# A change to a kernel

A Trainium2 kernel in Tile. Each change is traced through the code before it is run; then its result is given, and at the end why.

## The inputs

From the reference program:

~~~python
D_MODEL = 2048
BATCH = 1
SEQ = 256
DEPTH = 1
N_META = 16
CHUNK = 64
MIX_WIDTH = D_MODEL
GLA_WIDTH = MIX_WIDTH // 2
POOL_WIDTH = MIX_WIDTH - GLA_WIDTH
GLA_HEADS = 4
GLA_DV = GLA_WIDTH // GLA_HEADS
GLA_DK = GLA_DV // 2
GLA_KW = GLA_HEADS * GLA_DK
GATE_RANK = 16
GATE_TAU = 16.0
POOL_WINDOWS = (2, 4, 8, 16)
POOL_GROUPS = len(POOL_WINDOWS)
POOL_GC = POOL_WIDTH // POOL_GROUPS
D_FF = 4 * D_MODEL
EPS = 1e-6
SPLIT_POINTS = (
    GLA_KW,
    2 * GLA_KW,
    2 * GLA_KW + GLA_WIDTH,
    2 * GLA_KW + 2 * GLA_WIDTH,
    2 * GLA_KW + 2 * GLA_WIDTH + GATE_RANK,
)
D_IN = 2 * GLA_KW + 2 * GLA_WIDTH + GATE_RANK + POOL_WIDTH
kernel_name = "hybrid_gla_multiscale_pool_meta"
_drawn_inputs = setup_inputs
def setup_inputs(seed: int = 0) -> dict:
    key = jax.random.key(seed)
    ks = jax.random.split(key, 16)
    f32 = jnp.float32
    nrm = lambda k, shape, s: jax.random.normal(k, shape, f32) * s
    return {
        "x": nrm(ks[0], (BATCH, SEQ, D_MODEL), 1.0),
        "meta_tokens": nrm(ks[1], (N_META, D_MODEL), 1.0),
        "norm1_w": 1.0 + nrm(ks[2], (DEPTH, D_MODEL), 0.02),
        "w_in": nrm(ks[3], (DEPTH, D_MODEL, D_IN), D_MODEL ** -0.5),
        "gate_w2": nrm(ks[4], (DEPTH, GATE_RANK, GLA_KW), GATE_RANK ** -0.5),
        "gate_b": nrm(ks[5], (DEPTH, GLA_KW), 0.1),
        "gla_norm_w": 1.0 + nrm(ks[6], (DEPTH, GLA_DV), 0.02),
        "pool_w": nrm(ks[7], (DEPTH, POOL_GROUPS, POOL_GC, POOL_GC), POOL_GC ** -0.5),
        "pool_scale": 1.0 + nrm(ks[8], (DEPTH, POOL_WIDTH), 0.1),
        "w_out": nrm(ks[9], (DEPTH, MIX_WIDTH, D_MODEL), MIX_WIDTH ** -0.5),
        "norm2_w": 1.0 + nrm(ks[10], (DEPTH, D_MODEL), 0.02),
        "mlp_w1": nrm(ks[11], (DEPTH, D_MODEL, D_FF), D_MODEL ** -0.5),
        "mlp_w2": nrm(ks[12], (DEPTH, D_FF, D_MODEL), D_FF ** -0.5),
        "final_norm_w": 1.0 + nrm(ks[13], (D_MODEL,), 0.02),
    }
def setup_inputs(seed=0):
    import zlib
    import numpy as np
    out = dict(_drawn_inputs(seed))
    spreads = {}
    factors = {'norm1_w': 3.012,
     'gate_b': 3.486,
     'gla_norm_w': 20.308,
     'norm2_w': 10.806,
     'final_norm_w': 21.343,
     'pool_scale': 3.202}
    for name, (base, spread) in spreads.items():
        noise = np.random.default_rng([zlib.crc32(name.encode()), seed]).standard_normal(out[name].shape)
        drawn = base * np.exp(spread * noise) if base else spread * noise
        out[name] = __import__('jax').numpy.asarray(drawn.astype(out[name].dtype))
    for name, factor in factors.items():
        out[name] = (out[name] * factor).astype(out[name].dtype)
    return out
~~~

## The kernel

This version passes the check below.

~~~python
from contextlib import ExitStack
import concourse.bass as bass
import concourse.tile as tile
from concourse import mybir
from concourse._compat import with_exitstack
F32 = mybir.dt.float32
F32R = mybir.dt.float32r
I32 = mybir.dt.int32
AF = mybir.ActivationFunctionType
ALU = mybir.AluOpType
PSUM = bass.MemoryType.PSUM
P = 128
D = 2048
KD = D // P
S = 256
NT = S // P
META = 16
L = META + S
H = 4
DK = 128
DV = 256
RANK = 16
FF = 4 * D
GROUPS = 8
EPS = 1e-6
MAGIC = 0x5F3759DF
C_TRI, C_AFH, C_AFT, C_AFM, C_ID, C_ONE, C_MASK = 0, 128, 192, 320, 336, 464, 592
N_TRI, N_CONST = 336, 720
@with_exitstack
def hybrid_gla_pool_kernel(
    ctx: ExitStack,
    tc: tile.TileContext,
    wts: bass.AP,
    xT: bass.AP,
    x: bass.AP,
    meta: bass.AP,
    w_glr: bass.AP,
    gate_w2: bass.AP,
    rows: bass.AP,
    cols: bass.AP,
    pool_w: bass.AP,
    const: bass.AP,
    out: bass.AP,
):
    nc = tc.nc
    act, dve, pe = nc.scalar, nc.vector, nc.tensor
    cp = ctx.enter_context(tc.tile_pool(name="cp", bufs=1))
    big = ctx.enter_context(tc.tile_pool(name="big", bufs=1))
    mp = ctx.enter_context(tc.tile_pool(name="mp", bufs=4))
    rawp = ctx.enter_context(tc.tile_pool(name="rawp", bufs=3))
    hip = ctx.enter_context(tc.tile_pool(name="hip", bufs=4))
    lop = ctx.enter_context(tc.tile_pool(name="lop", bufs=4))
    accp = ctx.enter_context(tc.tile_pool(name="accp", bufs=4, space=PSUM))
    gpp = ctx.enter_context(tc.tile_pool(name="gpp", bufs=4, space=PSUM))
    gt = ctx.enter_context(tc.tile_pool(name="gt", bufs=4))
    gstack = ctx.enter_context(ExitStack())
    gq = gstack.enter_context(tc.tile_pool(name="gq", bufs=1))
    def acc():
        return accp.tile([P, 512], F32, tag="acc", name="acc")
    def gp():
        return gpp.tile([P, 512], F32, tag="gp", name="gp")
    def split(raw, hi, lo):
        act.copy(out=hi, in_=raw)
        dve.tensor_tensor(out=lo, in0=raw, in1=hi.bitcast(F32), op=ALU.subtract)
    side = []
    def idle():
        pass
    def run_side(n=1):
        for _ in range(min(n, len(side))):
            side.pop(0)()
    def raw_chunk(ci, parts=1):
        raw = rawp.tile([P, 2048], F32, tag="raw", name="raw")
        n = 2048 // parts
        for i in range(parts):
            nc.sync.dma_start(out=raw[:, i * n : (i + 1) * n], in_=wts[ci, :, i * n : (i + 1) * n])
        return raw
    def halves(raw):
        res = []
        for hf in range(2):
            hi = hip.tile([P, 1024], F32R, tag="hi", name="hi")
            lo = lop.tile([P, 1024], F32R, tag="lo", name="lo")
            split(raw[:, hf * 1024 : (hf + 1) * 1024], hi, lo)
            res.append((hi, lo))
        return res
    cst = cp.tile([P, N_CONST], F32, name="cst")
    ident = cst[:, C_ID : C_ID + P]
    col = cp.tile([P, 24], F32, name="col")
    n2, psc = col[:, 0:16], col[:, 16:24]
    one = cp.tile([P, 1], F32, name="one")
    dve.memset(one, 1.0)
    warm = cp.tile([P, 512], mybir.dt.bfloat16, name="warm")
    dve.memset(warm, 1.0)
    ps = gp()
    for _ in range(9):
        pe.matmul(ps, warm[:, :P], warm, start=True, stop=True)
    warm = cp.tile([P, 1], F32, name="warm1")
    act.activation(warm, one, AF.Exp)
    u_hi = big.tile([P, KD, L], F32R, tag="u_hi", name="u_hi")
    u_lo = big.tile([P, KD, L], F32R, tag="u_lo", name="u_lo")
    def load_x(k0, n):
        st = mp.tile([P, 4, L + 1], F32, tag="m", name="xTs")
        nc.sync.dma_start(out=st[:, :n], in_=xT[:, k0 : k0 + n, :])
        return st
    def make_u(k, st):
        w = st[:, L : L + 1]
        act.activation(u_hi[:, k, :], st[:, :L], AF.Copy, scale=w)
        dve.scalar_tensor_tensor(
            out=u_lo[:, k, :], in0=st[:, :L], scalar=w,
            in1=u_hi[:, k, :].bitcast(F32), op0=ALU.mult, op1=ALU.subtract,
        )
    early = gq.tile([P, 768], F32, tag="gw0", name="early")
    glr_raw, gb = early[:, 512:], early[:, :512]
    g2 = gq.tile([48, 512], F32, tag="gw1", name="g2")
    gnw = gq.tile([P, DV], F32, name="gnw")
    def rsqrt(dst, ssq, n, parts, w):
        v = cp.tile([P, w], F32, tag="rs_v", name="rs_v", bufs=2)[:parts]
        a = cp.tile([P, w], F32, tag="rs_a", name="rs_a", bufs=2)[:parts]
        dve.tensor_scalar(out=v, in0=ssq, scalar1=1.0 / n, scalar2=EPS, op0=ALU.mult, op1=ALU.add)
        dve.tensor_scalar(
            out=dst.bitcast(I32), in0=v.bitcast(I32), scalar1=-0.5, scalar2=float(MAGIC),
            op0=ALU.mult, op1=ALU.add,
        )
        for _ in range(3):
            dve.tensor_tensor(out=a, in0=v, in1=dst, op=ALU.mult)
            dve.scalar_tensor_tensor(out=a, in0=a, scalar=-0.5, in1=dst, op0=ALU.mult, op1=ALU.mult)
            dve.scalar_tensor_tensor(out=dst, in0=a, scalar=1.5, in1=dst, op0=ALU.add, op1=ALU.mult)
    ssq1 = cp.tile([P, 3], F32, name="ssq1")
    dve.memset(ssq1, 1.0)
    rstd = cp.tile([P, 3], F32, name="rstd")
    rbc = cp.tile([P, L], F32, name="rbc")
    def rms1():
        for t in range(3):
            n = P if t < 2 else META
            xn = mp.tile([P, D], F32, tag="m", name="xn")
            nc.sync.dma_start(out=xn[:n], in_=x[:, t, :] if t < 2 else meta)
            act.activation(xn[:n], xn[:n], AF.Square, accum_out=ssq1[:n, t : t + 1])
    def rms1_end():
        rsqrt(rstd, ssq1, D, P, 3)
    def rms1_rows():
        ps = gp()
        for t in range(3):
            n = P if t < 2 else META
            o = META + t * P if t < 2 else 0
            dg = gt.tile([P, P], F32, tag="sm", name="dg")
            dve.tensor_scalar(
                out=dg[:n, :n], in0=ident[:n, :n], scalar1=rstd[:n, t : t + 1], scalar2=None, op0=ALU.mult
            )
            pe.matmul(ps[:, o : o + n], cst[:n, C_ONE : C_ONE + P], dg[:n, :n], start=True, stop=True)
        dve.tensor_copy(out=rbc, in_=ps[:, :L])
    def ws_strip(raws, lo_t, side=None):
        n = L - lo_t
        ps = [acc(), acc()]
        for c, raw in enumerate(raws):
            if callable(raw):
                raw = raw()
            for hf, (hi, lo) in enumerate(halves(raw)):
                for j in range(4):
                    k = c * 8 + hf * 4 + j
                    for m in range(2):
                        o = ps[m][:, :n]
                        cs = slice(j * 256 + m * P, j * 256 + (m + 1) * P)
                        pe.matmul(o, hi[:, cs], u_hi[:, k, lo_t:L], start=k == 0, stop=False)
                        pe.matmul(o, hi[:, cs], u_lo[:, k, lo_t:L], start=False, stop=False)
                        pe.matmul(o, lo[:, cs], u_hi[:, k, lo_t:L], start=False, stop=k == KD - 1)
                run_side()
        return [p[:, :n] for p in ps]
    def as_chunk(ps, ci, a_hi, a_lo, off, ks, k0, first, last):
        hs = halves(raw_chunk(ci))
        for j in range(4):
            hi, lo = hs[j // 2]
            cs = slice((j % 2) * 512, (j % 2 + 1) * 512)
            k = k0 + j
            for t in range(NT):
                ts = slice(off + t * P, off + (t + 1) * P)
                st, sp = first and j == 0, last and j == 3
                pe.matmul(ps[t], a_hi[:, k, ts], hi[:, cs], start=st, stop=False)
                pe.matmul(ps[t], a_hi[:, k, ts], lo[:, cs], start=False, stop=False)
                pe.matmul(ps[t], a_lo[:, k, ts], hi[:, cs], start=False, stop=sp)
            if j % 2:
                run_side()
    kp = [acc() for _ in range(H)]
    for c in range(4):
        raw = rawp.tile([P, 2048], F32, tag="raw", name="raw")
        xs = {}
        if c == 0:
            steps = ((0, 1), (1, 1), (2, 2))
        else:
            steps = ((0, 4),)
        for o, n in steps:
            st = load_x(4 * c + o, n)
            for j in range(n):
                xs[o + j] = st[:, j]
            nc.sync.dma_start(
                out=raw[:, o * 512 : (o + n) * 512], in_=wts[c, :, o * 512 : (o + n) * 512]
            )
        w = []
        for hf in range(2):
            hi = hip.tile([P, 1024], F32R, tag="hi", name="hi")
            lo = lop.tile([P, 1024], F32R, tag="lo", name="lo")
            for j in (2 * hf, 2 * hf + 1):
                make_u(4 * c + j, xs[j])
                cs = slice((j % 2) * 512, (j % 2 + 1) * 512)
                split(raw[:, j * 512 : (j + 1) * 512], hi[:, cs], lo[:, cs])
            w.append((hi, lo))
        for jj in ((0,), (1,), (2, 3)) if c == 0 else ((0, 1), (2, 3)) if c < 3 else ((0, 1, 2, 3),):
            for m in range(H):
                for j in jj:
                    k = 4 * c + j
                    hi, lo = w[j // 2]
                    o = kp[m][:, :L]
                    cs = slice((j % 2) * 512 + m * P, (j % 2) * 512 + (m + 1) * P)
                    pe.matmul(o, hi[:, cs], u_hi[:, k, :], start=k == 0, stop=False)
                    pe.matmul(o, hi[:, cs], u_lo[:, k, :], start=False, stop=False)
                    pe.matmul(o, lo[:, cs], u_hi[:, k, :], start=False, stop=k == KD - 1)
    ci = 4
    nc.sync.dma_start(out=glr_raw, in_=w_glr)
    nc.sync.dma_start(out=cst, in_=const)
    nc.sync.dma_start(out=col, in_=cols)
    nc.sync.dma_start(out=g2, in_=gate_w2)
    nc.sync.dma_start(out=gb, in_=rows[:, 0:512].partition_broadcast(P))
    nc.sync.dma_start(out=gnw, in_=rows[:, 512:768].partition_broadcast(P))
    kT = [gq.tile([P, L], F32, name=f"kT{h}") for h in range(H)]
    for m in range(H):
        if m % 2:
            dve.tensor_copy(out=kT[m], in_=kp[m][:, :L])
        else:
            act.copy(out=kT[m], in_=kp[m][:, :L])
    def norm_k():
        for m in range(H):
            dve.tensor_tensor(out=kT[m], in0=kT[m], in1=rbc, op=ALU.mult)
    def norm_k_late():
        rms1_rows()
        norm_k()
    cr = gq.tile([P, N_TRI], F32R, name="cr")
    act.copy(out=cr, in_=cst[:, :N_TRI])
    side += [rms1, idle, idle, rms1_end, idle, norm_k_late]
    def ws_next(lo_t=0):
        nonlocal ci
        a, b = ci, ci + 1
        ci += 2
        return ws_strip([lambda: raw_chunk(a), lambda: raw_chunk(b)], lo_t)
    gl = gq.tile([P, KD, 48], F32R, tag="vn2", name="gl")
    glr_v = glr_raw.rearrange("p (k c) -> p k c", c=RANK)
    dve.memset(gl.bitcast(F32), 0.0)
    act.copy(out=gl[:, :, 0:16], in_=glr_v)
    dve.tensor_tensor(
        out=gl[:, :, 32:48], in0=glr_v, in1=gl[:, :, 0:16].bitcast(F32), op=ALU.subtract
    )
    ps = acc()
    for k in range(KD):
        pe.matmul(ps[:48, :L], gl[:, k, :], u_hi[:, k, :], start=k == 0, stop=False)
        pe.matmul(ps[:48, :L], gl[:, k, :], u_lo[:, k, :], start=False, stop=k == KD - 1)
    glrT = gq.tile([48, L], F32, name="glrT")
    act.copy(out=glrT, in_=ps[:48, :L])
    lgs = []
    def log_gates():
        lg, l_hi, l_lo = (mp.tile([P, 3, 512], d, tag="m", name="lg") for d in (F32, F32R, F32R))
        lgs.extend((l_hi, l_lo))
        g = mp.tile([P, 3, 512], F32, tag="m", name="g")
        dve.memset(g[:, 2], 0.0)
        for t in (2, 0, 1):
            n = P if t < 2 else META
            o = META + t * P if t < 2 else 0
            ps = gp()
            pe.matmul(ps[:n], glrT[:, o : o + n], g2, start=True, stop=True)
            dve.scalar_tensor_tensor(
                out=g[:n, t], in0=ps[:n], scalar=rstd[:n, t : t + 1], in1=gb[:n], op0=ALU.mult, op1=ALU.add
            )
        act.activation(lg, g, AF.Abs)
        act.activation(lg, lg, AF.Exp, scale=-1.0)
        act.activation(lg, lg, AF.Ln, bias=1.0)
        dve.scalar_tensor_tensor(out=lg, in0=g, scalar=0.0, in1=lg, op0=ALU.min, op1=ALU.subtract)
        split(lg, l_hi, l_lo)
    eG = [gq.tile([P, S], F32, name=f"eG{h}") for h in range(H)]
    ki = [gq.tile([P, S], F32, name=f"ki{h}") for h in range(H)]
    ke = [gq.tile([P, L], F32, name=f"ke{h}") for h in range(H)]
    ken = [gq.tile([P, 2 * DK], F32, name=f"ken{h}") for h in range(H)]
    dtot = gq.tile([P, H], F32, name="dtot")
    def gates(h, t):
        hs = slice(h * DK, (h + 1) * DK)
        ps = gp()
        if t < 2:
            n = 320 if t == 0 else 192
            r = cr[:, C_TRI : C_TRI + n]
            for i in range(2):
                pe.matmul(ps[:, :n], lgs[i][:, t, hs], r, start=i == 0, stop=i == 1)
            ts = slice(t * P, (t + 1) * P)
            act.activation(eG[h][:, ts], ps[:, 0:128], AF.Exp)
            act.activation(ki[h][:, ts], ps[:, 0:128], AF.Exp, scale=-1.0)
            act.activation(ke[h][:, 144 + 64 * t : 208 + 64 * t], ps[:, 128:192], AF.Exp)
            if t == 0:
                act.activation(ke[h][:, 16:144], ps[:, 192:320], AF.Exp)
        else:
            r = cr[:META, C_AFM : C_AFM + META]
            for i in range(2):
                pe.matmul(ps[:, :META], lgs[i][:META, 2, hs], r, start=i == 0, stop=i == 1)
            act.activation(ke[h][:, :META], ps[:, :META], AF.Exp)
            dve.tensor_tensor(out=ki[h], in0=kT[h][:, META:], in1=ki[h], op=ALU.mult)
            dve.tensor_tensor(out=ke[h][:, :144], in0=kT[h][:, :144], in1=ke[h][:, :144], op=ALU.mult)
            kv = ke[h][:, 144:].rearrange("p (t c) -> p t c", t=2)
            dve.tensor_tensor(
                out=kv, in0=kT[h][:, META:].rearrange("p (t c) -> p t c", t=2)[:, :, :64], in1=kv, op=ALU.mult
            )
            dve.tensor_tensor(
                out=dtot[:, h : h + 1], in0=eG[h][:, 63:64], in1=eG[h][:, 127:128], op=ALU.mult
            )
    def k_natural(h):
        ps = gp()
        pe.transpose(ps[:, :P], ke[h][:, META : META + P], ident)
        pe.transpose(ps[:META, P : 2 * P], ke[h][:, :META], ident)
        act.copy(out=ken[h][:, :P], in_=ps[:, :P])
        act.copy(out=ken[h][:META, P : 2 * P], in_=ps[:META, P : 2 * P])
    side += [log_gates, idle, idle]
    for h in range(H):
        for t in range(3):
            side.append(lambda h=h, t=t: gates(h, t))
    for h in range(H):
        side.append(lambda h=h: k_natural(h))
    vn = [gq.tile([P if t < 2 else META, H * DV], F32, tag=f"vn{t}", name=f"vn{t}") for t in range(3)]
    def values(i, p):
        vT = gt.tile([P, 544], F32, tag="tmp", name="vT")
        for m in range(2):
            dve.tensor_copy(out=vT[:, m * L : (m + 1) * L], in_=p[m])
        def back():
            for t in range(3):
                n = P if t < 2 else META
                o = META + t * P if t < 2 else 0
                ps = gp()
                for m in range(2):
                    pe.transpose(ps[:n, m * P : (m + 1) * P], vT[:, m * L + o : m * L + o + n], ident)
                act.activation(
                    vn[t][:, i * 256 : (i + 1) * 256], ps[:n, :256], AF.Copy, scale=rstd[:n, t : t + 1]
                )
        side.insert(0, back)
    for i in range(4):
        values(i, ws_next())
    qd = [gq.tile([P, S], F32, name=f"qd{h}") for h in range(H)]
    qi = [gq.tile([P, S], F32, name=f"qi{h}") for h in range(H)]
    st = mp.tile([P, H, 2, DV], F32, tag="m", name="st")
    sc = [gq.tile([P, S], F32, name=f"sc{h}") for h in range(H)]
    gw = [gq.tile([P, H * DV], F32, tag=f"gw{t}", name=f"gw{t}") for t in range(2)]
    ssqo = cp.tile([P, 2 * H], F32, name="ssqo")
    rso = cp.tile([P, 2 * H], F32, name="rso")
    def evac_q(h, p):
        dve.tensor_tensor(out=qd[h], in0=p, in1=rbc[:, META:], op=ALU.mult)
        dve.scalar_tensor_tensor(
            out=qd[h], in0=qd[h], scalar=float(DK) ** -0.5, in1=eG[h], op0=ALU.mult, op1=ALU.mult
        )
        qv, iv = (q[h].rearrange("p (t c) -> p t c", t=2) for q in (qd, qi))
        act.copy(out=iv[:, :, :64], in_=qv[:, :, :64])
        for t in range(2):
            dve.tensor_scalar(
                out=iv[:, t, 64:], in0=qv[:, t, 64:], scalar1=eG[h][:, t * P + 63 : t * P + 64],
                scalar2=None, op0=ALU.mult,
            )
    def states(h):
        vs = slice(h * DV, (h + 1) * DV)
        ps = gp()
        pe.matmul(ps[:, :DV], ken[h][:META, P : 2 * P], vn[2][:, vs], start=True, stop=True)
        act.copy(out=st[:, h, 0], in_=ps[:, :DV])
        ps = gp()
        pe.matmul(ps[:, :DV], ken[h][:, :P], vn[0][:, vs], start=True, stop=True)
        dve.scalar_tensor_tensor(
            out=st[:, h, 1], in0=st[:, h, 0], scalar=dtot[:, h : h + 1],
            in1=ps[:, :DV], op0=ALU.mult, op1=ALU.add,
        )
    def scores(h):
        ps = gp()
        dve.memset(sc[h], 0.0)
        for t in range(2):
            ts = slice(t * P, (t + 1) * P)
            pe.matmul(ps[:, ts], ki[h][:, ts], qd[h][:, ts], start=True, stop=True)
            pe.matmul(
                ps[:64, 256 + 64 * t : 320 + 64 * t], ke[h][:, 144 + 64 * t : 208 + 64 * t],
                qd[h][:, t * P + 64 : (t + 1) * P], start=True, stop=True,
            )
        for t in range(2):
            ts = slice(t * P, (t + 1) * P)
            dve.copy_predicated(
                out=sc[h][:, ts], mask=cst[:, C_MASK : C_MASK + P].bitcast(I32), data=ps[:, ts]
            )
        act.copy(
            out=sc[h][:64].rearrange("p (t c) -> p t c", t=2)[:, :, 64:],
            in_=ps[:64, 256:384].rearrange("p (t c) -> p t c", t=2),
        )
    def output(h, t):
        vs = slice(h * DV, (h + 1) * DV)
        ts = slice(t * P, (t + 1) * P)
        ps = gp()
        pe.matmul(ps[:, :DV], qi[h][:, ts], st[:, h, t], start=True, stop=False)
        pe.matmul(ps[:, :DV], sc[h][:, ts], vn[t][:, vs], start=False, stop=True)
        i = t * H + h
        junk = gt.tile([P, 544], F32, tag="tmp", name="junk")[:, :DV]
        act.activation(junk, ps[:, :DV], AF.Square, accum_out=ssqo[:, i : i + 1])
        dve.tensor_tensor(out=gw[t][:, vs], in0=ps[:, :DV], in1=gw[t][:, vs], op=ALU.mult)
    def evac_r(s, ps):
        for t in range(2):
            g = gw[t][:, s * 512 : (s + 1) * 512]
            act.activation(g, ps[t], AF.Silu, scale=rstd[:, t : t + 1])
            for h in range(2):
                dve.tensor_tensor(
                    out=g[:, h * DV : (h + 1) * DV], in0=g[:, h * DV : (h + 1) * DV], in1=gnw, op=ALU.mult
                )
    for i in range(2):
        p = ws_next(META)
        for m in range(2):
            evac_q(2 * i + m, p[m])
            side.append(lambda h=2 * i + m: states(h))
            side.append(lambda h=2 * i + m: scores(h))
    def evac_hl(hi, lo, ps):
        act.copy(out=hi, in_=ps)
        dve.tensor_tensor(out=lo, in0=ps, in1=hi.bitcast(F32), op=ALU.subtract)
    for s in range(2):
        rp = [acc(), acc()]
        for c in range(4):
            as_chunk(rp, ci, u_hi, u_lo, META, 4, 4 * c, c == 0, c == 3)
            ci += 1
        evac_r(s, rp)
        for h in (2 * s, 2 * s + 1):
            for t in range(2):
                side.append(lambda h=h, t=t: output(h, t))
    mg = []
    def gla_norm(t):
        rsqrt(rso[:, t * H : (t + 1) * H], ssqo[:, t * H : (t + 1) * H], DV, P, H)
        for h in range(H):
            vs = slice(h * DV, (h + 1) * DV)
            dve.tensor_scalar(
                out=gw[t][:, vs], in0=gw[t][:, vs], scalar1=rso[:, t * H + h : t * H + h + 1],
                scalar2=None, op0=ALU.mult,
            )
    def gla_T(t, b):
        if not mg:
            mg.append(mp.tile([P, 8, S], F32R, tag="m", name="mg_hi"))
            mg.append(mp.tile([P, 8, S], F32R, tag="m", name="mg_lo"))
        ps = gp()
        for j in range(4):
            k = b * 4 + j
            pe.transpose(ps[:, j * P : (j + 1) * P], gw[t][:, k * P : (k + 1) * P], ident)
        pv = ps.rearrange("p (j c) -> p j c", c=P)
        ts = slice(t * P, (t + 1) * P)
        evac_hl(mg[0][:, 4 * b : 4 * b + 4, ts], mg[1][:, 4 * b : 4 * b + 4, ts], pv)
    for t in range(2):
        side.append(lambda t=t: gla_norm(t))
        for b in range(2):
            side.append(lambda t=t, b=b: gla_T(t, b))
    mo = []
    def pooling(g, p):
        pu = gt.tile([P, 2, L], F32, tag="tmp", name="pu")
        for m in range(2):
            dve.tensor_tensor(out=pu[:, m], in0=p[m], in1=rbc, op=ALU.mult)
        pw = gt.tile([P, 2, 256], F32, tag="pw", name="pw", bufs=2)
        nc.sync.dma_start(out=pw, in_=pool_w[:, g])
        def rest():
            cur, lo = pu, 0
            for i in range(g + 1):
                w = 1 << i
                nxt = gt.tile([P, 2, L], F32, tag="tmp", name="win")
                lo += w
                dve.tensor_tensor(
                    out=nxt[:, :, lo:], in0=cur[:, :, lo:], in1=cur[:, :, lo - w : L - w], op=ALU.add
                )
                cur = nxt
            y = gt.tile([P, 2, L], F32, tag="tmp", name="y")[:, :, META:]
            dve.scalar_tensor_tensor(
                out=y, in0=cur[:, :, META:], scalar=1.0 / (2 << g), in1=pu[:, :, META:],
                op0=ALU.mult, op1=ALU.subtract,
            )
            wh = gt.tile([P, 4, 256], F32R, tag="wh", name="wh", bufs=1)
            wl = gt.tile([P, 4, 256], F32R, tag="wl", name="wl", bufs=1)
            split(pw, wh[:, :2], wl[:, :2])
            split(y, wh[:, 2:], wl[:, 2:])
            if not mo:
                mo.append(mp.tile([P, 8, S], F32R, tag="m", name="mo_hi"))
                mo.append(mp.tile([P, 8, S], F32R, tag="m", name="mo_lo"))
            for m in range(2):
                ps = gp()
                for k in range(2):
                    ms = slice(m * P, (m + 1) * P)
                    pe.matmul(ps[:, :S], wh[:, k, ms], wh[:, 2 + k], start=k == 0, stop=False)
                    pe.matmul(ps[:, :S], wh[:, k, ms], wl[:, 2 + k], start=False, stop=False)
                    pe.matmul(ps[:, :S], wl[:, k, ms], wh[:, 2 + k], start=False, stop=k == 1)
                c = 2 * g + m
                act.activation(mo[0][:, c], ps[:, :S], AF.Copy, scale=psc[:, c : c + 1])
                dve.scalar_tensor_tensor(
                    out=mo[1][:, c], in0=ps[:, :S], scalar=psc[:, c : c + 1],
                    in1=mo[0][:, c].bitcast(F32), op0=ALU.mult, op1=ALU.subtract,
                )
        return rest
    for g in range(4):
        p = ws_next()
        if g == 3:
            while side:
                side.pop(0)()
        side.append(pooling(g, p))
    gstack.close()
    lp = ctx.enter_context(tc.tile_pool(name="lp", bufs=1))
    zt = ctx.enter_context(tc.tile_pool(name="zt", bufs=3))
    h = lp.tile([P, NT, D], F32, name="h")
    for t in range(NT):
        nc.sync.dma_start(out=h[:, t, :], in_=x[:, t, :])
    fw = lp.tile([P, D], F32, name="fw")
    nc.gpsimd.dma_start(out=fw, in_=rows[:, 768 : 768 + D].partition_broadcast(P))
    dve.tensor_scalar(out=fw, in0=fw, scalar1=-1.0 / 8192.0, scalar2=None, op0=ALU.mult)
    ssq2 = cp.tile([P, NT, 4], F32, name="ssq2")
    rs2 = cp.tile([P, NT], F32, name="rs2")
    tot = cp.tile([P, NT], F32, name="tot")
    ssq3 = cp.tile([P, NT, 5], F32, name="ssq3")
    rs3 = cp.tile([P, NT], F32, name="rs3")
    u2_hi = big.tile([P, KD, S], F32R, tag="u_hi", name="u2_hi")
    u2_lo = big.tile([P, KD, S], F32R, tag="u_lo", name="u2_lo")
    def add_h(p, t, a, b, ssq=None):
        hs = h[:, t, a:b]
        dve.tensor_tensor(out=hs, in0=p, in1=hs, op=ALU.add)
        if ssq is not None:
            junk = zt.tile([P, 512], F32, tag="r", name="junk2")[:, : b - a]
            act.activation(junk, hs, AF.Square, accum_out=ssq)
    def turn4(src):
        ps = gp()
        for j in range(4):
            pe.transpose(ps[:, j * P : (j + 1) * P], src[:, j * P : (j + 1) * P], ident)
        return ps
    def make_u2(s, t):
        ps = turn4(h[:, t, s * 512 : (s + 1) * 512])
        ts = slice(t * P, (t + 1) * P)
        for j in range(4):
            k = 4 * s + j
            pj = ps[:, j * P : (j + 1) * P]
            act.activation(u2_hi[:, k, ts], pj, AF.Copy, scale=n2[:, k : k + 1])
            dve.scalar_tensor_tensor(
                out=u2_lo[:, k, ts], in0=pj, scalar=n2[:, k : k + 1],
                in1=u2_hi[:, k, ts].bitcast(F32), op0=ALU.mult, op1=ALU.subtract,
            )
    wo = {}
    for src, s in (("g", 0), ("g", 1), ("o", 0), ("o", 1), ("g", 2), ("o", 2), ("g", 3), ("o", 3)):
        if src == "g":
            wo[s] = [acc(), acc()]
        a = mg if src == "g" else mo
        for c in range(2):
            as_chunk(wo[s], ci, a[0], a[1], 0, 4, 4 * c, src == "g" and c == 0, src == "o" and c == 1)
            ci += 1
        if src == "o":
            for t in range(NT):
                add_h(wo[s][t], t, s * 512, (s + 1) * 512, ssq2[:, t, s : s + 1])
            for t in range(NT):
                side.append(lambda s=s, t=t: make_u2(s, t))
    for t in range(NT):
        dve.tensor_reduce(out=tot[:, t : t + 1], in_=ssq2[:, t, :], axis=mybir.AxisListType.X, op=ALU.add)
    rsqrt(rs2, tot, D, P, NT)
    dve.tensor_tensor(out=rs2, in0=rs2, in1=rs2, op=ALU.mult)
    rz = {}
    def mlp1(g):
        nonlocal ci
        z_hi = mp.tile([P, 8, S], F32R, tag="m", name="z_hi")
        z_lo = mp.tile([P, 8, S], F32R, tag="m", name="z_lo")
        rz[g] = (z_hi, z_lo)
        for s in range(2):
            ps = [acc(), acc()]
            for c in range(4):
                as_chunk(ps, ci, u2_hi, u2_lo, 0, 4, 4 * c, c == 0, c == 3)
                ci += 1
            for t in range(NT):
                r = zt.tile([P, 512], F32, tag="r", name="r")
                act.activation(r, ps[t], AF.Relu, scale=rs2[:, t : t + 1])
                q = zt.tile([P, 512], F32, tag="q", name="q")
                dve.scalar_tensor_tensor(
                    out=q, in0=ps[t], scalar=0.0, in1=r, op0=ALU.max, op1=ALU.mult
                )
                def back(s=s, t=t, q=q):
                    pv = turn4(q).rearrange("p (j c) -> p j c", c=P)
                    ts = slice(t * P, (t + 1) * P)
                    evac_hl(z_hi[:, 4 * s : 4 * s + 4, ts], z_lo[:, 4 * s : 4 * s + 4, ts], pv)
                side.append(back)
    def mlp2(g):
        nonlocal ci
        z_hi, z_lo = rz.pop(g)
        for s in range(4):
            ps = [acc(), acc()]
            for c in range(2):
                as_chunk(ps, ci, z_hi, z_lo, 0, 4, 4 * c, c == 0, c == 1)
                ci += 1
            for t in range(NT):
                add_h(ps[t], t, s * 512, (s + 1) * 512)
    mlp1(0)
    for g in range(1, GROUPS):
        mlp1(g)
        mlp2(g - 1)
    z_hi, z_lo = rz.pop(GROUPS - 1)
    e_hi = big.tile([P, KD, S], F32R, tag="u_hi", name="e_hi").rearrange("p k c -> p (k c)")
    e_lo = big.tile([P, KD, S], F32R, tag="u_lo", name="e_lo").rearrange("p k c -> p (k c)")
    def finish(t, n):
        dve.tensor_reduce(out=tot[:, t : t + 1], in_=ssq3[:, t, :n], axis=mybir.AxisListType.X, op=ALU.add)
        v, a, y = (cp.tile([P, 1], F32, name=f"fin{i}{t}") for i in range(3))
        dve.tensor_scalar(out=v, in0=tot[:, t : t + 1], scalar1=1.0 / D, scalar2=EPS, op0=ALU.mult, op1=ALU.add)
        dve.tensor_scalar(
            out=y.bitcast(I32), in0=v.bitcast(I32), scalar1=-0.5, scalar2=float(MAGIC), op0=ALU.mult, op1=ALU.add
        )
        f = 3.0
        for i in range(3):
            dve.scalar_tensor_tensor(out=a, in0=y, scalar=v, in1=y, op0=ALU.mult, op1=ALU.mult)
            o = y if i < 2 else rs3[:, t : t + 1]
            dve.scalar_tensor_tensor(out=o, in0=a, scalar=-f, in1=y, op0=ALU.add, op1=ALU.mult)
            f = 12.0 if i == 0 else 768.0
        for s in range(4):
            hs = h[:, t, s * 512 : (s + 1) * 512]
            if s % 2:
                act.activation(hs, hs, AF.Copy, scale=rs3[:, t : t + 1])
            else:
                dve.tensor_scalar(out=hs, in0=hs, scalar1=rs3[:, t : t + 1], scalar2=None, op0=ALU.mult)
            nc.sync.dma_start(out=out[t * P : (t + 1) * P, s * 512 : (s + 1) * 512], in_=hs)
    tail = []
    for s in range(4):
        ws = []
        for c in range(2):
            raw = raw_chunk(ci)
            ci += 1
            if s == 2:
                for hf in range(2):
                    o = c * 2048 + hf * 1024
                    hi, lo = e_hi[:, o : o + 1024], e_lo[:, o : o + 1024]
                    split(raw[:, hf * 1024 : (hf + 1) * 1024], hi, lo)
                    ws.append((hi, lo))
            else:
                ws += halves(raw)
        tail.append(ws)
        todo = ((0, (s,)), (1, (s,))) if s < 2 else () if s == 2 else ((0, (2, 3)), (1, (2, 3)))
        for t, strips in todo:
            for q in strips:
                parts = 2 if (t, q) == (1, 3) else 1
                w = 512 // parts
                for i in range(parts):
                    ps = acc()
                    for k in range(8):
                        hi, lo = tail[q][k // 2]
                        cs = slice((k % 2) * 512 + i * w, (k % 2) * 512 + (i + 1) * w)
                        ts = slice(t * P, (t + 1) * P)
                        pe.matmul(ps[:, :w], z_hi[:, k, ts], hi[:, cs], start=k == 0, stop=False)
                        pe.matmul(ps[:, :w], z_hi[:, k, ts], lo[:, cs], start=False, stop=False)
                        pe.matmul(ps[:, :w], z_lo[:, k, ts], hi[:, cs], start=False, stop=k == 7)
                    a = q * 512 + i * w
                    add_h(ps[:, :w], t, a, a + w, ssq3[:, t, q + i : q + i + 1])
                    dve.tensor_tensor(
                        out=h[:, t, a : a + w], in0=h[:, t, a : a + w], in1=fw[:, a : a + w], op=ALU.mult
                    )
            if s == 3:
                finish(t, 4 + t)
def _weights(np, w_in, w_out, w1, w2):
    def ws(a):
        n = a.shape[1] // 256
        b = a.reshape(2, 8, P, n, 256).transpose(3, 0, 2, 1, 4)
        return b.reshape(n * 2, P, 2048)
    def st(a):
        c, n = a.shape[0] // 512, a.shape[1] // 512
        b = a.reshape(c, 4, P, n, 512).transpose(3, 0, 2, 1, 4)
        return b.reshape(n, c, P, 2048)
    parts = [st(w_in[:, 512:1024]).reshape(-1, P, 2048), ws(w_in[:, 1024:2048]), ws(w_in[:, 0:512])]
    parts.append(st(w_in[:, 2048:3072]).reshape(-1, P, 2048))
    parts.append(ws(w_in[:, 3088:4112]))
    o = st(w_out)
    for s, half in ((0, 0), (1, 0), (0, 1), (1, 1), (2, 0), (2, 1), (3, 0), (3, 1)):
        parts.append(o[s, 2 * half : 2 * half + 2])
    a, b = st(w1), st(w2)
    def m1(g):
        parts.append(a[2 * g : 2 * g + 2].reshape(-1, P, 2048))
    def m2(g):
        parts.append(b[:, 2 * g : 2 * g + 2].reshape(-1, P, 2048))
    m1(0)
    for g in range(1, GROUPS):
        m1(g)
        m2(g - 1)
    m2(GROUPS - 1)
    return np.concatenate(parts, axis=0)
def _constants(np):
    c = np.zeros((P, N_CONST), np.float32)
    i = np.arange(P)
    same = (i[:, None] // 64) == (i[None, :] // 64)
    upto = same & (i[:, None] <= i[None, :])
    c[:, C_ID : C_ID + P] = np.eye(P)
    c[:, C_TRI : C_TRI + P] = upto / 16.0
    c[:, C_AFH : C_AFH + 64] = (same & (i[:, None] > i[None, :]))[:, :64] / 16.0
    c[:, C_AFT : C_AFT + P] = (i[:, None] > i[None, :]) / 16.0
    c[:, C_ONE : C_ONE + P] = 1.0
    c[:, C_MASK : C_MASK + P] = upto
    j = np.arange(META)
    c[:META, C_AFM : C_AFM + META] = (j[:, None] > j[None, :]) / 16.0
    return c
def kernel(**inputs):
    import numpy as np
    import concourse.bacc as bacc
    from concourse.bass_utils import run_bass_kernel_spmd
    f = {n: np.asarray(a) for n, a in inputs.items()}
    x, meta = f["x"][0], f["meta_tokens"]
    w_in = f["w_in"][0]
    seq = np.concatenate([meta, x], axis=0)
    g2 = np.zeros((48, 512), np.float32)
    g2[0:16] = f["gate_w2"][0]
    g2[32:48] = f["gate_w2"][0]
    arrays = {
        "wts": _weights(np, w_in, f["w_out"][0], f["mlp_w1"][0], f["mlp_w2"][0]),
        "xT": np.concatenate([seq, f["norm1_w"]], axis=0).T.reshape(KD, P, L + 1).transpose(1, 0, 2),
        "x": x.reshape(NT, P, D).transpose(1, 0, 2),
        "meta": meta,
        "w_glr": w_in[:, 3072:3088].reshape(KD, P, RANK).transpose(1, 0, 2).reshape(P, KD * RANK),
        "gate_w2": g2,
        "rows": np.concatenate([f["gate_b"][0], f["gla_norm_w"][0], f["final_norm_w"]])[None, :],
        "cols": np.concatenate(
            [f["norm2_w"][0].reshape(KD, P).T,
             f["pool_scale"][0].reshape(8, P).T], axis=1),
        "pool_w": f["pool_w"][0].reshape(4, 2, P, 256).transpose(2, 0, 1, 3),
        "const": _constants(np),
    }
    arrays = {f"in_{n}": np.ascontiguousarray(a) for n, a in arrays.items()}
    nc = bacc.Bacc("TRN2", target_bir_lowering=False, num_devices=1)
    args = [
        nc.dram_tensor(n, a.shape, mybir.dt.from_np(a.dtype), kind="ExternalInput").ap()
        for n, a in arrays.items()
    ]
    args.append(nc.dram_tensor("out_0", (S, D), F32, kind="ExternalOutput").ap())
    with tile.TileContext(nc) as tc:
        hybrid_gla_pool_kernel(tc, *args)
    r = run_bass_kernel_spmd(nc, [arrays], core_ids=[0])
    return np.asarray(r.results[0]["out_0"]).reshape(1, S, D)
~~~

## The check

Each version is built for the chip and then run in the instruction-level simulator with its race detector on. The run must end, and the outputs must be finite and agree with the reference within bounds. A version can fail by a data race, a semaphore race, a deadlock, NaN or inf, wrong values, a read of memory that it has not written, or a refusal by the build. The simulator fills memory that was never written with NaN and refuses most reads of bytes that still belong to an earlier tile. Tile gives a tile its slot at its first write; tiles of one tag take their slots in the order in which the code first writes them, while other ready work may be reordered; a deadlock over slots is found when the kernel is built.

## Change 1, to the kernel above

~~~diff
--- before.py
+++ after.py
@@ -128,12 +128,13 @@
     dve.memset(ssq1, 1.0)
     rstd = cp.tile([P, 3], F32, name="rstd")
     rbc = cp.tile([P, L], F32, name="rbc")
-    def rms1():
-        for t in range(3):
-            n = P if t < 2 else META
-            xn = mp.tile([P, D], F32, tag="m", name="xn")
-            nc.sync.dma_start(out=xn[:n], in_=x[:, t, :] if t < 2 else meta)
-            act.activation(xn[:n], xn[:n], AF.Square, accum_out=ssq1[:n, t : t + 1])
+    xn = {}
+    def rms1_load(t):
+        xn[t] = mp.tile([P, D], F32, tag="m", name="xn")
+        nc.sync.dma_start(out=xn[t] if t < 2 else xn[t][:META], in_=x[:, t, :] if t < 2 else meta)
+    def rms1_sum(t):
+        v = xn[t] if t < 2 else xn[t][:META]
+        act.activation(v, v, AF.Square, accum_out=ssq1[: P if t < 2 else META, t : t + 1])
     def rms1_end():
         rsqrt(rstd, ssq1, D, P, 3)
     def rms1_rows():
@@ -233,7 +234,13 @@
         norm_k()
     cr = gq.tile([P, N_TRI], F32R, name="cr")
     act.copy(out=cr, in_=cst[:, :N_TRI])
-    side += [rms1, idle, idle, rms1_end, idle, norm_k_late]
+    for t in range(3):
+        side.append(lambda t=t: rms1_sum(t))
+    side += [idle, rms1_end, idle, norm_k_late]
+    def first_loads():
+        for t in range(3):
+            rms1_load(t)
+    side.insert(0, first_loads)
     def ws_next(lo_t=0):
         nonlocal ci
         a, b = ci, ci + 1
@@ -312,8 +319,10 @@
         act.copy(out=ken[h][:META, P : 2 * P], in_=ps[:META, P : 2 * P])
     side += [log_gates, idle, idle]
     for h in range(H):
-        for t in range(3):
+        for t in range(2):
             side.append(lambda h=h, t=t: gates(h, t))
+    for h in range(H):
+        side.append(lambda h=h: gates(h, 2))
     for h in range(H):
         side.append(lambda h=h: k_natural(h))
     vn = [gq.tile([P if t < 2 else META, H * DV], F32, tag=f"vn{t}", name=f"vn{t}") for t in range(3)]
@@ -499,8 +508,10 @@
     for t in range(NT):
         nc.sync.dma_start(out=h[:, t, :], in_=x[:, t, :])
     fw = lp.tile([P, D], F32, name="fw")
-    nc.gpsimd.dma_start(out=fw, in_=rows[:, 768 : 768 + D].partition_broadcast(P))
-    dve.tensor_scalar(out=fw, in0=fw, scalar1=-1.0 / 8192.0, scalar2=None, op0=ALU.mult)
+    def load_fw():
+        nc.sync.dma_start(out=fw, in_=rows[:, 768 : 768 + D].partition_broadcast(P))
+    def scale_fw():
+        dve.tensor_scalar(out=fw, in0=fw, scalar1=-1.0 / 8192.0, scalar2=None, op0=ALU.mult)
     ssq2 = cp.tile([P, NT, 4], F32, name="ssq2")
     rs2 = cp.tile([P, NT], F32, name="rs2")
     tot = cp.tile([P, NT], F32, name="tot")
@@ -581,6 +592,7 @@
             for t in range(NT):
                 add_h(ps[t], t, s * 512, (s + 1) * 512)
     mlp1(0)
+    side += [load_fw, idle, idle, idle, scale_fw]
     for g in range(1, GROUPS):
         mlp1(g)
         mlp2(g - 1)
~~~

### Trace

1. The diff, hunk by hunk.
- `rms1` becomes `first_loads` (three `rms1_load`) and three `rms1_sum`. It touches pool `mp` tag "m" (4 slots), `x`, `meta` and `ssq1`.
- The head of `side` changes from six items to eight: `first_loads`, `sum0`, `sum1`, `sum2`, `idle`, `rms1_end`, `idle`, `norm_k_late`.
- The gate callbacks: all `gates(h, 0)` and `gates(h, 1)` come first, then four `gates(h, 2)`. They touch `eG`, `ki`, `ke`, `dtot` and a "gp" PSUM bank each.
- `fw`: the DMA moves from the gpsimd queue to the sync queue. Load and scale become callbacks.
- After `mlp1(0)`: five entries are appended to `side`.

2. Loads and sums. `xn[t] = mp.tile([P, D], F32, tag="m", name="xn")` makes three tiles of tag "m", 8192 bytes per partition each. Could they jam the four slots? The `xTs` tiles before them are last read by `make_u`, all issued earlier, so their slots free without help from later code. The three tiles then take three slots, and each is released after its sum. For t=2 the load writes `xn[t][:META]` and the sum reads `xn[t][:META]`, the same 16 partitions. `ssq1` is preset by `dve.memset(ssq1, 1.0)`, so rows 16 to 127 of column 2 hold 1.0. The closure reads `xn[t]` at pop time, after `first_loads` has filled the dictionary. Nothing wrong here.

3. Pops per strip. In `ws_strip` the call `run_side()` sits in the body of `for hf, (hi, lo) in enumerate(halves(raw))`, after the `j` loop. Two chunks times two halves gives four pops per strip. Before the first `ws_next()` nothing calls `run_side`: the k projection loop and the `gl` matmuls contain none. So the first strip starts with the eight-item head intact, followed by `log_gates`, two idles, twelve gates and four `k_natural`.

4. Who writes `rstd`, and when? Its only writer is `rsqrt(rstd, ssq1, D, P, 3)` inside `rms1_end`. The tile is made by `rstd = cp.tile([P, 3], F32, name="rstd")` with no memset; the memset above it is for `ssq1`.

Before the change, strip 0 popped `rms1`, `idle`, `idle`, `rms1_end`: the fourth pop wrote `rstd`. After the change, strip 0 pops `first_loads`, `sum0`, `sum1`, `sum2`. The remaining head is `idle`, `rms1_end`, `idle`, `norm_k_late`.

5. What comes next in program order? `values(0, p)` copies the strip into `vT` and ends with `side.insert(0, back)`, so `back` goes to the front, ahead of `rms1_end`. Strip 1 pops `back`, `idle`, `rms1_end`, `idle`. Thus the first pop of strip 1 issues, for t=0,
`act.activation(vn[t][:, i * 256 : (i + 1) * 256], ps[:n, :256], AF.Copy, scale=rstd[:n, t : t + 1])`
with i=0, two pops before the instructions that first write `rstd`.

Could the dependency tracker repair this? It orders by the accesses traced so far; a read traced before the write has no producer, and the later write would only be ordered after the read. A tile also gets its slot at its first write, so at this read `rstd` has none. The order cannot be inverted by scheduling. All three columns are read, for t=0, 1 and 2, and none is written. This is a read of memory that nothing wrote, on every schedule.

6. Do the later strips show the same? Strip 1 writes `rstd` at its third pop. Strip 2 pops `back` for i=1, then `norm_k_late`, `log_gates`, `idle`: `rstd` exists by then. `rms1_rows`, called in `norm_k_late`, also comes after `rms1_end`. So only the i=0 `back` is early, but that one covers `vn` columns 0 to 255 of all three tiles.

7. Gate order against `evac_q`. Twenty pops happen before the first `evac_q`: eight head items, four backs, three of the log group, and then five gates: h0 t0, h0 t1, h1 t0, h1 t1, h2 t0. `evac_q(0)` and `evac_q(1)` read `eG[0]` and `eG[1]`, both complete. The fifth strip is itself the last four of those twenty pops. The sixth strip adds four: h2 t1, h3 t0, h3 t1, and `gates(0, 2)`, so `eG[2]` and `eG[3]` are written before `evac_q(2)` and `evac_q(3)`. `rbc` came from `norm_k_late` in strip 2.

`gates(h, 2)` still precedes `k_natural(h)`, `states(h)` and `scores(h)`, since `side` is first in, first out apart from the backs. `dtot` and `ki` are therefore multiplied in before use. The reorder is sound.

8. `gw` shares tags `gw0` and `gw1` with `early` and `g2`. Their last readers, in `log_gates` and the `gl` setup, are issued well before `evac_r` first writes `gw`. The drain loop `while side: side.pop(0)()` at g == 3 still empties the gated-attention work, if any is left, before `gstack.close()`.

9. `fw`. `load_fw` and `scale_fw` are appended after `mlp1(0)`, behind whatever transposes are pending. `mlp1(1)` has eight chunks with two pops each, sixteen in total, so both run there, load before scale. The first reader is the `in1=fw[:, a : a + w]` multiply in the tail loop, after all groups. A partition broadcast on the sync queue keeps the dtype; the Trainium skill allows plain DMAs on the hardware-generated path and reserves casts and accumulation for the gpsimd one. The move is harmless.

10. Weighing. One fault was found, and it is certain: the first `back` reads `rstd` before `rms1_end` has been issued, because the head of `side` now holds two more entries while strip 0 still pops four. The form could be a refusal of an unwritten tile or a NaN in `vn`, but the cause met first is the read of never-written memory. The other hunks close. The forecast is a failure as a read of unwritten memory.

Verdict before the run: it reads memory that it has not written, or goes out of bounds (chance of passing: 3 in 100).

### Result

The version deadlocked.

~~~text
DeadlockException: Deadlock detected!
Tile wh_2410 (needed by I-2412, InstTensorCopy from kernel.py::63) is waiting for a slot of tag 'wh' (without tag= or offset=, a tile's tag is its name) of pool 'gt' (bufs=1); all of that tag's slots are held by wh_2344.
Tile pw_2493 (needed by I-2494, InstDMACopy from kernel.py::461) is waiting for a slot of tag 'pw' (without tag= or offset=, a tile's tag is its name) of pool 'gt' (bufs=2); all of that tag's slots are held by pw_2108, pw_2271.
Tile y_2342 (needed by I-2343, InstTensorScalarPtr from kernel.py::473) is waiting for a slot of tag 'tmp' of pool 'gt' (bufs=4); all of that tag's slots are held by pu_1947, pu_2105, pu_2268, win_2340.
Tile acc_2617 (needed by I-2629, InstMatmult from kernel.py::177) is waiting for a slot of tag 'acc' (without tag= or offset=, a tile's tag is its name) of pool 'accp' (bufs=4); all of that tag's slots are held by acc_2273, acc_2274, acc_2513, acc_2514.
Tile hi_2689 (needed by I-2691, InstTensorCopy from kernel.py::63) is waiting for a slot of tag 'hi' (without tag= or offset=, a tile's tag is its name) of pool 'hip' (bufs=4); all of that tag's slots are held by hi_2621, hi_2625, hi_2655, hi_2659.
Tile raw_2821 (needed by I-2822, InstDMACopy from kernel.py::75) is waiting for a slot of tag 'raw' (without tag= or offset=, a tile's tag is its name) of pool 'rawp' (bufs=3); all of that tag's slots are held by raw_2687, raw_2721, raw_2761.
If the tiles on a line above must be live at the same time, raise bufs= for their tag or give some of them another tag.
  line 730, in kernel: with tile.TileContext(nc) as tc:
~~~

## Trying a fix

y_2342 lacks a "tmp" slot: pu_1947, pu_2105, pu_2268 and win_2340 hold all four. The two extra head entries cause this. Entries ahead of the first pooling `rest` rise from 51 to 53, while strips through g=2 make 16 + 8 + 16 + 12 = 52 pops. That `rest` therefore moves from pop 52 to pop 54, after the third `pu` is written. Its window takes the last slot; `y` has none, though `pu_1947` is still needed until `y`. wh_2344 then blocks wh_2410; the other waits follow. The same shift puts the first `back` ahead of `rms1_end`, as step 5 found. The repair needs six head entries, `rms1_end` fourth. Calling `first_loads` directly and dropping one `idle` supplies both; more "tmp" slots would leave `rstd` unwritten.

~~~diff
--- before.py
+++ after.py
@@ -237,9 +237,9 @@
     for t in range(3):
         side.append(lambda t=t: rms1_sum(t))
-    side += [idle, rms1_end, idle, norm_k_late]
+    side += [rms1_end, idle, norm_k_late]
     def first_loads():
         for t in range(3):
             rms1_load(t)
-    side.insert(0, first_loads)
+    first_loads()
     def ws_next(lo_t=0):
         nonlocal ci
~~~

Strip 0 now pops three sums and `rms1_end`, so `rstd` is written before the first `back`. The first `rest` returns to pop 52, before the third `pu`. The direct loads take three "m" slots freed by earlier `make_u` calls and released by the sums before `log_gates` needs four. With 20 pops before `evac_q(0)`, all t=0 gates and `eG[0]`, `eG[1]` are complete; `gates(h, 2)` still precedes `k_natural(h)`. The remaining risk is the later `fw` load, which the build never reached. Chance of passing: 91 in 100.

The patched version passed the check.

The run confirms that the patched version builds and passes the simulator's check; it was not run on a chip. It did not test the two edits, or the mend of `rstd`, alone. The patch cures the fault by restoring the callback count. It gives up `first_loads` as a queued entry and one `idle`. "Needs six head entries" is too strict: with four "tmp" slots the first `rest` may have at most 51 entries ahead of it, and, as long as `back` goes to the front of `side`, `rms1_end` must be among the first four pops. By that count, with the direct call kept, the first `idle` could move behind `rms1_end` and one of the two idles after `log_gates` could be dropped instead; that was not run.

## Why change 1 failed

The deciding rule, stated with the check, is that the tiles of one tag are first written in the code's order, so a delayed callback takes its place in that order when it is popped. Before the change the first pooling `rest` ran one strip earlier, with only two `pu` tiles live, which left two of the four "tmp" slots for its window and `y`.

The code shows a second rule, though no message reported its breach: a read traced before a tile's first write is not served by that write. `rms1_end` as the fourth pop had kept `rstd` safe.

On a chip. The build stops while the instructions are being ordered, so no program exists and nothing reaches a chip.

The trace in hindsight. No step visited `pooling`. Step 8 came nearest, with "The drain loop `while side: side.pop(0)()` at g == 3 still empties the gated-attention work", and never asked how late `rest` runs. Steps 3 and 7 counted pops correctly but stopped at `evac_q`; carrying the count on to the pooling strips, and setting the live "tmp" tiles against `bufs=4`, would have shown the cycle.

Steps 4 and 5 read the order of the code correctly. That is a separate fault, masked by the build's stop, and the patched version lacks it because `rms1_end` is popped in strip 0, before the first `back`. Step 5's remark that `rstd` has no slot at that read was not shown to stop the build, and the message names no `rstd`. Step 10 ranked the read first without checking for a failure during building.

To carry over. When callbacks are added to a queue drained at fixed points, recount the pops to the end of the queue, and check how many tiles of each tag are live when each delayed callback runs against that tag's `bufs`.
